# A change to a kernel

A Trainium2 kernel in raw Bass for eight cores. Each change is traced through the code before it is run; then its result is given, and at the end why.

## The inputs

From the reference program:

~~~python
D_MODEL = 1024
BATCH = 1
SEQ = 1024
DEPTH = 1
CHUNK = 64
CONV_DIM = 512
CONV_GROUPS = 8
CONV_WIDTH = 31
N_HEADS = 8
N_KV_HEADS = 2
HEAD_DIM = 64
GQA = N_HEADS // N_KV_HEADS
Q_DIM = N_HEADS * HEAD_DIM
KV_DIM = N_KV_HEADS * HEAD_DIM
MIX_DIM = CONV_DIM + Q_DIM
IN_DIM = 2 * CONV_DIM + Q_DIM + 2 * KV_DIM
WINDOW = 128
WINDOW_CHUNKS = WINDOW // CHUNK
BAND = WINDOW_CHUNKS * CHUNK
D_FF = 2816
N_SUB = 3
RES_WEIGHTS = (0.5, 1.0, 0.5)
EPS = 1e-6
NEG_INF = -1e30
kernel_name = "hymba_conformer_swa_sink_alibi_macaron"
_drawn_inputs = setup_inputs
def setup_inputs(seed: int = 0) -> dict:
    key = jax.random.key(seed)
    ks = jax.random.split(key, 20)
    f32 = jnp.float32
    def nrm(k, shape, fan_in):
        return jax.random.normal(k, shape, f32) * (fan_in ** -0.5)
    return {
        "x": jax.random.normal(ks[0], (BATCH, SEQ, D_MODEL), f32),
        "c": jax.random.normal(ks[1], (BATCH, D_MODEL), f32),
        "ada_w": nrm(ks[2], (DEPTH, D_MODEL, 3 * N_SUB * D_MODEL), D_MODEL),
        "ada_b": 0.01 * jax.random.normal(ks[3], (DEPTH, 3 * N_SUB * D_MODEL), f32),
        "norm_pre": 1.0 + 0.01 * jax.random.normal(ks[4], (DEPTH, N_SUB, D_MODEL), f32),
        "norm_post": 1.0 + 0.01 * jax.random.normal(ks[5], (DEPTH, N_SUB, D_MODEL), f32),
        "ffn1_w_gate": nrm(ks[6], (DEPTH, D_MODEL, D_FF), D_MODEL),
        "ffn1_w_up": nrm(ks[7], (DEPTH, D_MODEL, D_FF), D_MODEL),
        "ffn1_w_down": nrm(ks[8], (DEPTH, D_FF, D_MODEL), D_FF),
        "ffn2_w_gate": nrm(ks[9], (DEPTH, D_MODEL, D_FF), D_MODEL),
        "ffn2_w_up": nrm(ks[10], (DEPTH, D_MODEL, D_FF), D_MODEL),
        "ffn2_w_down": nrm(ks[11], (DEPTH, D_FF, D_MODEL), D_FF),
        "mix_w_in": nrm(ks[12], (DEPTH, D_MODEL, IN_DIM), D_MODEL),
        "conv_w": nrm(ks[13], (DEPTH, CONV_WIDTH, 1, CONV_DIM), CONV_WIDTH),
        "conv_b": 0.01 * jax.random.normal(ks[14], (DEPTH, CONV_DIM), f32),
        "conv_ln_g": 1.0 + 0.01 * jax.random.normal(ks[15], (DEPTH, CONV_DIM), f32),
        "conv_ln_b": 0.01 * jax.random.normal(ks[16], (DEPTH, CONV_DIM), f32),
        "attn_sinks": jax.random.normal(ks[17], (DEPTH, N_HEADS), f32),
        "mix_w_out": nrm(ks[18], (DEPTH, MIX_DIM, D_MODEL), MIX_DIM),
    }
def setup_inputs(seed=0):
    import zlib
    import numpy as np
    out = dict(_drawn_inputs(seed))
    spreads = {}
    factors = {'ada_b': 4.024,
     'norm_pre': 7.872,
     'norm_post': 8.0,
     'conv_b': 64.0,
     'conv_ln_g': 64.0,
     'conv_ln_b': 64.0,
     'attn_sinks': 8.0}
    for name, (base, spread) in spreads.items():
        noise = np.random.default_rng([zlib.crc32(name.encode()), seed]).standard_normal(out[name].shape)
        drawn = base * np.exp(spread * noise) if base else spread * noise
        out[name] = __import__('jax').numpy.asarray(drawn.astype(out[name].dtype))
    for name, factor in factors.items():
        out[name] = (out[name] * factor).astype(out[name].dtype)
    return out
~~~

## The kernel

This version passes the check below. Parts that the changes do not touch are left out, as marked.

~~~python
import numpy as np
import concourse.bass as bass
import concourse.mybir as mybir
from contextlib import ExitStack
from concourse.bass_utils import run_bass_kernel_spmd
F32, F32R = mybir.dt.float32, mybir.dt.float32r
ALU, ACT, AX = mybir.AluOpType, mybir.ActivationFunctionType, mybir.AxisListType
N_CORES = 8
P = 128
SEQ, D = 1024, 1024
KT = D // P
OWN = SEQ // N_CORES
CH = 64
HALO = CH
FF = 2816
NF = FF // P
NU = FF // (2 * P)
CONV, TAPS = 512, 31
CT = CONV // P
NH, HD = 8, 64
EPS = 1e-6
# ... lines 22 to 27 left out
TOK = (HALO + OWN, HALO + OWN, OWN)
# ... lines 29 to 38 left out
DIAGS = 24
ADA = KT // 2
ROW_MODS = {0: (0, 1, 2, 3), 5: (0, 1, 2, 3), 6: (2, 3), 7: (0, 1, 2, 3), 8: (0, 1, 2, 3)}
PAIR = 2 * P
# ... lines 43 to 85 left out
DVE_ADAS = [b for b in STREAM if b[0] == "ada" and b not in PE_ADAS]
HALVED = (("gu", 0), ("gu", 1))
EARLY = ("g2", 1, 0)
def build_program():
# ... lines 90 to 96 stand in the diff
    dn_d = [ext(f"dn{i}", [NF // 2, P, BLK]) for i in range(2)]
    in_d, out_d = ext("w_in", [NT // 2, P, BLK]), ext("w_out", [KT // 2, P, BLK])
    y_d = ext("y", [OWN, D], "ExternalOutput")
    ctx = ExitStack()
    def sb(name, shape, dt=F32):
        return ctx.enter_context(nc.sbuf_tensor(name, shape, dt))
    def sem(name):
        return ctx.enter_context(nc.semaphore(name))
    with ctx:
        raw = sb("raw", [P, RAW, BLK])
        w_hi, w_lo = sb("w_hi", [P, WS, BLK], F32R), sb("w_lo", [P, WS, BLK], F32R)
        h = sb("h", [P, KT * 2 * TOK[0]], F32R)
        act = sb("act", [P, 2 * 4 * P], F32R)
        x_own, x_halo = sb("x_own_sb", [P, D]), sb("x_halo_sb", [P, D])
# ... lines 111 to 116 stand in the diff
        silu_c = sb("silu_c", [P, D])
        silu_pad, tanh_col = sb("silu_pad", [P, KT, 32]), sb("tanh_col", [P, KT])
        silu_col = silu_pad[:, :, 0]
        mod_rows = silu_c[:, :]
        c_row = gate_b[0:1, :]
        gB, uB = sb("gB", [P, TOK[0]]), sb("uB", [P, TOK[0]])
        gs, us = sb("gs", [P, TOK[0]]), sb("us", [P, TOK[0]])
        th, sg, a_f = sb("th", [P, 2 * P]), sb("sg", [P, 2 * P]), sb("a_f", [P, 2 * P])
# ... lines 125 to 130 stand in the diff
        q_buf = hf_buf[:, 0:512].rearrange("p (c g t) -> p c g t", c=2, g=4)
        v_tok = hf_buf[:, 512:768].rearrange("p (c d) -> p c d", c=2)
        k_buf, v_buf = gB, uB
# ... lines 134 to 140 stand in the diff
        amul, gcol = sb("amul", [P, 3, KT]), sb("gcol", [P, 3, KT])
        ssq, root = sb("ssq", [P, 6, 2]), sb("root", [P, 6, 2])
        var, newt = sb("var", [P, 6, 2]), sb("newt", [P, 6, 2])
        half_ssq, mean0 = sb("half_ssq", [P, 3, 2]), sb("mean0", [P, 3])
        eps_col, loaded = sb("eps_col", [P, 1]), sb("loaded", [P, 8])
        sm = sb("sm", [P, 7, NH])
        maskadd = sb("maskadd", [P, 1])
        MX, NEGM, DIFF, SUMS, ES, DEN, RDEN = range(7)
        pgu = ctx.enter_context(nc.psum_tensor("pgu", [P, 4 * 512], F32))
        py = ctx.enter_context(nc.psum_tensor("py", [P, D], F32))
        ph = ctx.enter_context(nc.psum_tensor("ph", [P, D], F32))
        def bank(n):
            return pgu[:, n * 512:(n + 1) * 512]
        def h_view(s):
            return h[:, 0:KT * 2 * TOK[s]].rearrange("p (k c) -> p k c", k=KT)
        T = TOK[0]
        def act1(f):
            return hf_buf[:, (f % 4) * T:(f % 4 + 1) * T]
# ... lines 159 to 168 left out
        first_row = xn[:, 0:2 * PAIR].rearrange("p (i n) -> p i n", i=2)
        mod_bank = (ph, py, py, ph)
        mod_cols = (ph[:, 768:768 + KT], py[:, 512:512 + KT], py[:, 512:512 + KT], ph[:, 768:768 + KT])
        raw_in = [sem(f"raw_in{i}") for i in range(RAW)]
        c_in, cols_in, x_in, xh_in = sem("c_in"), sem("cols_in"), sem("x_in"), sem("xh_in")
        y_out = sem("y_out")
        const_r, dist_r, iota_r, lnh_r = sem("const_r"), sem("dist_r"), sem("iota_r"), sem("lnh_r")
        c_mm, thc_r, silu_r = sem("c_mm"), sem("thc_r"), sem("silu_r")
        thcol_r, silucol_r = sem("thcol_r"), sem("silucol_r")
# ... lines 178 to 184 stand in the diff
        half_r, mean0_r = sem("half_r"), sem("mean0_r")
        gB_r, uB_r, th_r = sem("gB_r"), sem("uB_r"), sem("th_r")
        g_sum, sg_r, u_sum, a_r = sem("g_sum"), sem("sg_r"), sem("u_sum"), sem("a_r")
# ... lines 188 to 194 stand in the diff
        tapd_r, tapp_r, tap_mm = sem("tapd_r"), sem("tapp_r"), sem("tap_mm")
        conv_v, conv_a = sem("conv_v"), sem("conv_a")
        vt_mm, vt_r = sem("vt_mm"), sem("vt_r")
        s_mm, s_r, mx_r, p_r, pn_r = sem("s_mm"), sem("s_r"), sem("mx_r"), sem("p_r"), sem("pn_r")
        pT_mm, pTa_r, pTv_r, o_mm = sem("pT_mm"), sem("pTa_r"), sem("pTv_r"), sem("o_mm")
        o_hi_r, o_lo_r = sem("o_hi_r"), sem("o_lo_r")
        mean_mm, cen_r, sq_r, var_mm = sem("mean_mm"), sem("cen_r"), sem("sq_r"), sem("var_mm")
        lroot_r, yn_r, lth_r, lf_r, c_hi_r, c_lo_r = sem("lroot_r"), sem("yn_r"), sem("lth_r"), sem("lf_r"), sem("c_hi_r"), sem("c_lo_r")
        out_mm, laf_r = sem("out_mm"), sem("laf_r")
        act_self, dve_self, pool_self = sem("act_self"), sem("dve_self"), sem("pool_self")
# ... lines 205 to 218 left out
        def diag_by(n):
            by = POOL_DIAG[:n + 1]
            return (tapp_r, sum(by)) if by[n] else (tapd_r, n + 1 - sum(by))
# ... lines 222 to 227 stand in the diff
        def t_bank(s, jj):
            if s == 0 and jj >= 2:
                return py[:, (jj - 2) * 512:(jj - 1) * 512]
            return bank(jj if s else jj + 2)
# ... lines 232 to 251 left out
        block = ctx.enter_context(nc.Block())
        @block.sync
        def _(sp):
# ... lines 255 to 261 stand in the diff
                if n >= RAW:
                    old = STREAM[n - RAW]
                    if old[0] == "ada":
                        if old in PE_ADAS:
                            sp.wait_ge(row_mm, PE_ADAS.index(old) + 1)
                        else:
                            sp.wait_ge(ada_used, 2 * (DVE_ADAS.index(old) + 1))
                    elif old[:2] == ("dn", 0):
                        sp.wait_ge(*used(old))
                    else:
                        wait_split(sp, old)
                dst, landed, _ = raw_at(b)
                sp.dma_start(dst, sources[b[0]](b)).then_inc(landed, 16)
            for n in range(2):
                d = slice(n * D // 2, (n + 1) * D // 2)
                sp.wait_ge(x1_r, 3 + n)
                sp.dma_start(y_d[:, d], x_own[:, d]).then_inc(y_out, 16)
            sp.wait_ge(y_out, 32)
        @block.gpsimd
        def _(pool):
            one = Chain(pool, pool_self)
# ... lines 283 to 298 left out
            def tap_diags(first, end):
                for n in range(first, end):
# ... lines 301 to 307 left out
                    nc.gpsimd.tensor_scalar(tapd[:, n % DIAGS, :], ident[:, :], tap_of(n), None, ALU.mult).then_inc(tapp_r, 1)
            tap_diags(0, PE_TAPS)
            pool.wait_ge(yn_r, 1)
            for ct in range(CT):
                last = nc.gpsimd.tensor_scalar(ybuf[:, P * ct:P * (ct + 1)], cacc[:, ct, :], lng_col[:, ct:ct + 1],
                                               lnb_col[:, ct:ct + 1], ALU.mult, ALU.add)
            last.then_inc(laf_r, 1)
        @block.scalar
        def _(a):
            one = Chain(a, act_self)
            act_fn = nc.scalar.activation
            def split_hi(b, first=0, end=BLK):
                src, landed, count = raw_at(b)
                a.wait_ge(landed, count)
# ... lines 322 to 332 stand in the diff
                if n >= 2:
                    a.wait_ge(col_mm, n - 1)
                act_fn(first_row[:, n % 2, :], first_at(n)[0], ACT.Copy).then_inc(row_r, 1)
            def group_rows(g):
# ... lines 337 to 341 left out
                width = PAIR * len(GROUPS[g])
                act_fn(mod_rows[:, 0:width], mod_bank[g][:, 0:width], ACT.Copy).then_inc(grp_r, 1)
            def load_table(fn):
                n = next(loads)
                act_fn(loaded[:, n:n + 1], eps_col[:, :], fn)
            def pre_norm(s):
                if s == 0:
                    a.wait_ge(const_r, 1)
# ... lines 350 to 364 stand in the diff
                n, T = 4 * s + jj, TOK[s]
                a.wait_ge(t_mm, n + 1)
                a.wait_ge(mods_r, mods_at(3 * s + 1, 2 * jj))
                if n >= 2:
                    a.wait_ge(h_lo_r, n - 1)
                for i in range(2):
                    j = 2 * jj + i
                    last = act_fn(hf[:, n % 2, i * T:(i + 1) * T], t_bank(s, jj)[:, i * T:(i + 1) * T], ACT.Identity,
                                  bias=modcol[:, 3 * s, j:j + 1], scale=amul[:, s, j:j + 1])
                one(last)
                act_fn(h_view(s)[:, 2 * jj:2 * jj + 2, 0:T],
                       hf[:, n % 2, 0:2 * T].rearrange("p (i t) -> p i t", i=2), ACT.Copy).then_inc(h_hi_r, 1)
            def ffn1():
                for f in range(NF):
# ... lines 379 to 385 left out
                    act_fn(gB[:, :], G[:, T:2 * T], ACT.Copy).then_inc(gB_r, 1)
# ... lines 387 to 389 left out
                    act_fn(th[:, 0:T], gs[:, :], ACT.Tanh, scale=0.5).then_inc(th_r, 1)
# ... lines 391 to 395 left out
                    act_fn(uB[:, :], up[:, T:2 * T], ACT.Copy).then_inc(uB_r, 1)
# ... lines 397 to 399 left out
            def act2_hi(f):
                a.wait_ge(a2_mm, f + 1)
                if f >= 2:
                    a.wait_ge(down_mm, NF // 2 + f - 2)
                act_fn(act2(f)[:, 0:2 * P], bank(2 + f % 2)[:, 0:2 * P], ACT.Copy).then_inc(act2_hi_r, 1)
            def ffn2():
                for f in range(NU):
# ... lines 407 to 416 left out
                    act_fn(th[:, :], bank(f % 2)[:, 0:2 * P], ACT.Tanh, scale=0.5).then_inc(th2_r, 1)
                    if f == GATE2:
                        gate(2)
                load_table(ACT.Sqrt)
                act2_hi(NU - 1)
            def gate(s):
                a.wait_ge(gb_mm, s + 1)
                if s:
# ... lines 425 to 430 stand in the diff
                    act_fn(sbuf_s[:, d], py[:, d], ACT.Square, accum_out=half_ssq[:, s, n:n + 1]).then_inc(half_r, 1)
                a.wait_ge(half_r, 2 * s + 2)
                a.wait_ge(mean0_r, s + 1)
# ... lines 434 to 447 stand in the diff
            first_copy(2)
            h_hi(0, 1)
            h_hi(0, 2)
# ... lines 451 to 464 left out
            def tile(ti):
# ... lines 466 to 469 left out
                own = HALO if kind == "q" else 0
                act_fn(tB[:, ti % 2, own:], bank(ti % 4)[:, T + own:2 * T], ACT.Copy,
                       scale=float(HD) ** -0.5 if kind == "q" else 1.0).then_inc(tB_r, 1)
                if kind == "b":
# ... lines 474 to 476 left out
                    act_fn(th[:, 0:T], gs[:, :], ACT.Tanh, scale=0.5).then_inc(pth_r, 1)
            def tap_diags(first, end):
                for n in range(first, end):
# ... lines 480 to 485 left out
                    act_fn(tapd[:, n % DIAGS, :], ident[:, :], ACT.Copy,
                           scale=tap_of(n)).then_inc(tapd_r, 1)
            done = 0
            for ti in range(GLU):
# ... lines 490 to 495 left out
                done = min(done + 3, DIAGS)
# ... lines 497 to 508 left out
            act_fn(ybuf[:, 0:512], cacc[:, :, :].rearrange("p c t -> p (c t)"), ACT.Square).then_inc(sq_r, 1)
            tile(GLU + 2)
            a.wait_ge(var_mm, 1)
            act_fn(ln_root[:, :], ph[:, 640:768], ACT.Sqrt, bias=eps_col[:, :], scale=1.0 / CONV).then_inc(lroot_r, 1)
# ... lines 513 to 518 left out
            for ct in range(CT):
                last = act_fn(ybuf[:, 512 + P * ct:512 + P * (ct + 1)], cacc[:, ct, :], ACT.Tanh,
                              bias=lnb_col[:, ct:ct + 1], scale=lng_col[:, ct:ct + 1])
            last.then_inc(lth_r, 1)
            a.wait_ge(vt_mm, 1)
            act_fn(v_tok[:, :, :], ph[:, 256:512].rearrange("p (c d) -> p c d", c=2), ACT.Copy).then_inc(vt_r, 1)
            a.wait_ge(lf_r, 1)
            act_fn(mix_c[:, :, 0:OWN], ybuf[:, 512:1024].rearrange("p (c t) -> p c t", c=CT),
                   ACT.Copy).then_inc(c_hi_r, 1)
            split_hi(("g2", 0, 0))
            for kv in range(2):
                heads = slice(4 * kv, 4 * kv + 4)
                a.wait_ge(mx_r, kv + 1)
                for i in range(4 * kv, 4 * kv + 4):
                    act_fn(s_view[:, i, :], s_view[:, i, :], ACT.Exp, bias=sm[:, NEGM, i:i + 1],
                           accum_out=sm[:, SUMS, i:i + 1])
                act_fn(sm[:, ES, heads], sm[:, DIFF, heads], ACT.Exp).then_inc(p_r, 1)
            load_table(ACT.Sqrt)
            a.wait_ge(pT_mm, 1)
            act_fn(pT[:, 0:512], bank(2), ACT.Copy).then_inc(pTa_r, 1)
            a.wait_ge(o_mm, 1)
            act_fn(mix_a[:, :, 0:OWN].rearrange("p g (c t) -> p c g t", c=2),
                   bank(0).rearrange("p (c g t) -> p c g t", c=2, g=4), ACT.Copy).then_inc(o_hi_r, 1)
# ... lines 542 to 550 left out
        def _(dve):
            one = Chain(dve, dve_self)
            TTo, TS, STT = nc.vector.tensor_tensor, nc.vector.tensor_scalar, nc.vector.scalar_tensor_tensor
            def split_lo(b):
                dve.wait_ge(hi_r, split_at(b))
                hi, lo = split_of(b)
                TTo(lo, raw_at(b)[0], hi.bitcast(F32), ALU.subtract).then_inc(lo_r, 1)
            def split_lo_half(b, half):
                at = slice(half * D, (half + 1) * D)
                dve.wait_ge(hi_r, split_at(b) - 1 + half)
                hi, lo = split_of(b)
                TTo(lo[:, at], raw_at(b)[0][:, at], hi[:, at].bitcast(F32), ALU.subtract).then_inc(lo_r, 1)
            def ada(b, r):
                src, landed, count = raw_at(b)
# ... lines 565 to 568 left out
                STT(half, half, 1.0, silu_c[:, :], ALU.mult, ALU.mult,
                    accum_out=modacc[:, m, j:j + 1]).then_inc(ada_used, 1)
# ... lines 571 to 576 left out
            def modulation(m, first, end, group=None):
                s, part, at = m // 3, m % 3, slice(first, end)
# ... lines 579 to 583 left out
                elif m == 0:
                    dve.wait_ge(col_mm, end // 2)
                    sums = first_at(first // 2)[1]
                else:
                    dve.wait_ge(ada_used, 2 * (DVE_ADAS.index(("ada", ADA * m + (end - 1) // 2)) + 1))
# ... lines 589 to 592 left out
                if part == 1:
                    one(ins)
                    ins = STT(amul[:, s, at], modcol[:, m, at], 1.0, of(NPRE + KT * s),
                              ALU.add, ALU.mult)
                if part == 2:
                    one(ins)
                    ins = STT(gcol[:, s, at], modcol[:, m, at], RES[s], of(NPOST + KT * s), ALU.mult, ALU.mult)
                ins.then_inc(mods_r, 1)
            def gate_diag(s):
                dve.wait_ge(mods_r, mods_at(3 * s + 2))
                for j in range(KT):
                    last = TS(gate_buf[s][:, j * P:(j + 1) * P], ident[:, :], gcol[:, s, j:j + 1], None, ALU.mult)
# ... lines 605 to 614 stand in the diff
                def middle(self):
                    dve.wait_ge(dve_self, self.at)
                    self.at = one.mark(STT(self.t, self.y, self.v, self.y, ALU.mult, ALU.mult))
                def end(self):
                    dve.wait_ge(dve_self, self.at)
                    self.at = one.mark(STT(self.y, self.t, 3.0, self.y, ALU.subtract, ALU.mult))
                def ready(self):
                    dve.wait_ge(dve_self, self.at)
                def all(self):
                    self.middle()
                    self.end()
                    self.ready()
            def first_norms():
                dve.wait_ge(ssq_r, 1)
                own = InverseNorm(r_x, 0, 0)
                dve.wait_ge(ssqh_r, 1)
                halo = InverseNorm(r_x, 0, 1)
# ... lines 632 to 641 stand in the diff
                dve.wait_ge(t_mm, n + 1)
                dve.wait_ge(mods_r, mods_at(3 * s + 1, 2 * jj))
                if n >= 2:
                    dve.wait_ge(h_lo_r, n - 1)
                for i in range(2):
                    j = 2 * jj + i
                    last = TS(hf[:, n % 2, i * T:(i + 1) * T], t_bank(s, jj)[:, i * T:(i + 1) * T],
                              amul[:, s, j:j + 1], modcol[:, 3 * s, j:j + 1], ALU.mult, ALU.add)
                one(last)
                input_at[n] = one.mark(nc.vector.tensor_copy(
                    h_view(s)[:, 2 * jj:2 * jj + 2, 0:T], hf[:, n % 2, 0:2 * T].rearrange("p (i t) -> p i t", i=2)))
            def h_lo(s, jj):
                n, T = 4 * s + jj, TOK[s]
                if INPUT_BY[s][jj] == "V":
                    dve.wait_ge(dve_self, input_at[n])
# ... lines 657 to 659 left out
                TTo(hv[:, :, T:2 * T], hf[:, n % 2, 0:2 * T].rearrange("p (i t) -> p i t", i=2),
                    hv[:, :, 0:T].bitcast(F32), ALU.subtract).then_inc(h_lo_r, 1)
# ... lines 662 to 666 left out
            def ffn1():
                late = []
                for f in range(NF):
# ... lines 670 to 672 left out
                    TTo(gs[:, :], G[:, 0:T], gB[:, :], ALU.add).then_inc(g_sum, 1)
# ... lines 674 to 682 left out
                    STT(sg[:, 0:T], th[:, 0:T], 1.0, gs[:, :], ALU.add, ALU.mult).then_inc(sg_r, 1)
                    dve.wait_ge(uB_r, f + 1)
                    TTo(us[:, :], up[:, 0:T], uB[:, :], ALU.add).then_inc(u_sum, 1)
# ... lines 686 to 689 left out
                    STT(act1(f), us[:, :], 0.5, sg[:, 0:T], ALU.mult, ALU.mult).then_inc(a_r, 1)
                    for b, r in halves[-1:]:
                        ada(b, r)
            def act2_lo(f):
                dve.wait_ge(act2_hi_r, f + 1)
                at = act2(f)
                TTo(at[:, 2 * P:4 * P], bank(2 + f % 2)[:, 0:2 * P], at[:, 0:2 * P].bitcast(F32),
                    ALU.subtract).then_inc(act2_lo_r, 1)
            def ffn2():
                for f in range(NU):
# ... lines 700 to 709 left out
                    STT(sg[:, :], th[:, :], 1.0, gate_up[:, 0:2 * P], ALU.add, ALU.mult).then_inc(sg2_r, 1)
# ... lines 711 to 713 left out
                    STT(a_f[:, :], sg[:, :], 0.5, gate_up[:, 2 * P:4 * P], ALU.mult, ALU.mult).then_inc(a2_r, 1)
                act2_lo(NU - 1)
            def residual(s):
                dve.wait_ge(gb_r, s + 1)
                for n in range(2):
                    d = slice(n * 512, (n + 1) * 512)
                    dve.wait_ge(half_r, 2 * s + n + 1)
                    if n == 0:
                        TS(mean0[:, s:s + 1], half_ssq[:, s, 0:1], 1.0 / D, EPS, ALU.mult, ALU.add).then_inc(mean0_r, 1)
                    at = one.mark(TTo(xn[:, d], py[:, d], gate_b[:, d], ALU.mult))
                dve.wait_ge(mean0_r, s + 1)
                dve.wait_ge(ssq_r, 2 * s + 2)
                InverseNorm(r_y, 2 * s + 1, 0, halves=s).all()
                dve.wait_ge(dve_self, at)
                parts = 2 if s == 2 else 1
                for n in range(parts):
                    d = slice(n * D // parts, (n + 1) * D // parts)
# ... lines 731 to 761 stand in the diff
                TS(cols[:, LNG:LNG + CT], cols[:, LNG:LNG + CT], -0.25, None, ALU.mult)
                TS(cols[:, LNB:LNB + CT], cols[:, LNB:LNB + CT], 0.5, None, ALU.mult).then_inc(lnh_r, 1)
# ... lines 764 to 770 stand in the diff
                nc.vector.tensor_copy(dist[:, 0, HALO:P], dist[:, 1, HALO:P]).then_inc(dist_r, 1)
            dve.wait_ge(thcol_r, 1)
            dve.wait_ge(const_r, 1)
            STT(silu_col[:, :], tanh_col[:, :], 1.0, cols[:, CCOL:CCOL + KT], ALU.add, ALU.mult).then_inc(silucol_r, 1)
            constants()
            dve.wait_ge(thc_r, 1)
            STT(silu_c[:, :], ybuf[:, :], 1.0, pgu[:, 0:D], ALU.add, ALU.mult).then_inc(silu_r, 1)
            dve.wait_ge(silu_r, 1)
# ... lines 779 to 796 left out
            h_lo(0, 3)
            for half in range(2):
                split_lo_half(HALVED[1], half)
# ... lines 800 to 806 stand in the diff
            dve.wait_ge(lnh_r, 1)
            dve.wait_ge(dist_r, 1)
            chain = [0, 0]
            def conv_tap(ct, tap):
                src = u_buf[:, ct, HALO - TAPS + 1 + tap:HALO - TAPS + 1 + tap + OWN]
# ... lines 812 to 819 left out
                else:
                    dve.wait_ge(dve_self, chain[tap % 2])
                    ins = STT(to, src, wt, to, ALU.mult, ALU.add)
                chain[tap % 2] = one.mark(ins)
                if tap == TAPS - 1:
                    dve.wait_ge(dve_self, one.n)
                    TTo(cacc[:, ct, :], cacc[:, ct, :], codd[:, :], ALU.add).then_inc(conv_v, 1)
            def tile(ti):
# ... lines 828 to 831 left out
                if kind == "b":
                    TTo(gs[:, :], b[:, 0:T], lo, ALU.add).then_inc(tile_r, 1)
                elif kind == "a":
                    TTo(us[:, :], b[:, 0:T], lo, ALU.add).then_inc(tile_r, 1)
# ... lines 836 to 838 left out
                    TS(u_buf[:, j, 0:HALO], u_buf[:, j, 0:HALO], valid, None, ALU.mult).then_inc(u_r, 1)
                elif kind in "kv":
                    TTo((k_buf if kind == "k" else v_buf)[:, :], b[:, 0:T], lo, ALU.add).then_inc(tile_r, 1)
                else:
                    own = slice(HALO, T)
                    STT(q_buf[:, :, j, :], b[:, own].rearrange("p (c t) -> p c t", c=2), float(HD) ** -0.5,
                        lo[:, own].rearrange("p (c t) -> p c t", c=2), ALU.mult, ALU.add).then_inc(tile_r, 1)
            taps = [(ct, tap) for ct in CONV_DVE for tap in range(TAPS)]
            done = 0
# ... lines 848 to 885 left out
            dve.wait_ge(gb_mm, 2)
            nc.vector.tensor_copy(gate_b[:, :], py[:, :]).then_inc(gb_r, 1)
# ... lines 888 to 890 left out
            STT(ybuf[:, 512:1024], ybuf[:, 512:1024], 1.0, ybuf[:, 0:512], ALU.add, ALU.mult).then_inc(lf_r, 1)
# ... lines 892 to 901 left out
            TTo(mix_c[:, :, OWN:2 * OWN], ybuf[:, 512:1024].rearrange("p (c t) -> p c t", c=CT),
                mix_c[:, :, 0:OWN].bitcast(F32), ALU.subtract).then_inc(c_lo_r, 1)
            for kv in range(2):
# ... lines 905 to 908 left out
                dve.wait_ge(dve_self, scores_at)
# ... lines 910 to 912 left out
                TTo(sm[:, DIFF, heads], sink, mx, ALU.subtract).then_inc(mx_r, 1)
# ... lines 914 to 923 left out
            nc.vector.tensor_copy(pT[:, 512:1024], bank(3)).then_inc(pTv_r, 1)
# ... lines 925 to 937 left out
        def _(pe):
            mm = nc.tensor.matmul
            def transposes(s):
                T = TOK[s]
# ... lines 942 to 958 stand in the diff
                    pe.wait_ge(landed, count)
                    for k in tiles:
                        last = mm(ph[0:1, i * PAIR:(i + 1) * PAIR], silu_col[:, k:k + 1], src[:, k * PAIR:(k + 1) * PAIR],
                                  start=k == 0, stop=k == KT - 1)
                    if k == KT - 1:
                        last.then_inc(row_mm, 1)
            def group_mm(g, blocks):
# ... lines 966 to 972 stand in the diff
                    last.then_inc(row_mm, 1)
# ... lines 974 to 980 stand in the diff
                pe.wait_ge(landed, count)
                if n >= 2:
                    pe.wait_ge(mods_r, mods_at(1, 2 * (n - 2)))
                for k in range(KT):
                    q = slice(32 * (k % 4), 32 * (k % 4) + 32)
                    last = mm(first_at(n)[0][q, :], silu_pad[:, k, :], src[:, k * PAIR:(k + 1) * PAIR],
# ... lines 987 to 994 left out
            def first_unit(n, *chunks):
                hi, lo = split_of(("gu", 0))
                pe.wait_ge(silu_r, 1)
                pe.wait_ge(lo_r, n + 1)
                for jj in chunks:
                    pe.wait_ge(h_lo_r, jj + 1)
                    last = project(bank(n), 0, hi[:, n * D:(n + 1) * D], lo[:, n * D:(n + 1) * D],
                                   range(2 * jj, 2 * jj + 2))
# ... lines 1003 to 1008 stand in the diff
                first_cols(0)
                first_cols(1)
                first_rows(2)
# ... lines 1012 to 1018 left out
            def project(dst, s, whi, wlo, tiles=range(KT), own=False):
                hv = h_view(s)
                for k in tiles:
                    w = slice(k * P, (k + 1) * P)
                    at, h_k, h_hi = dst[:, 0:2 * T], hv[:, k, :], hv[:, k, 0:T]
                    to = dst[:, 0:T]
                    if own:
                        at, h_k = (x.rearrange("p (c t) -> p c t", c=2)[:, :, HALO:T] for x in (at, h_k))
# ... lines 1027 to 1049 left out
            def rows_out(tiles, first, stop, done=None):
# ... lines 1051 to 1058 left out
                if not stop:
                    last.then_inc(done, 1)
            def halves(b):
                return [[x[:, r * D:(r + 1) * D] for x in split_of(b)] for r in range(2)]
            def dn_half(f):
                src, landed, count = raw_at(("dn", 0, f // 2))
                pe.wait_ge(landed, count)
                return src[:, (f % 2) * D:(f % 2 + 1) * D]
            def own_rows(f):
                w = dn_half(f)
                pe.wait_ge(a_r, f + 1)
                for n in range(2):
                    d = slice(n * 512, (n + 1) * 512)
                    last = mm(py[:, d], act1(f)[:, HALO:T], w[:, d], start=f == 0, stop=f == NF - 1)
                    if f == NF - 1:
                        last.then_inc(py_mm, 1)
                if f % 2 and f < NF - 1:
# ... lines 1076 to 1086 stand in the diff
                b = ("dn", 1, f)
                wait_split(pe, b)
                pe.wait_ge(act2_lo_r, f + 1)
                at = act2(f)
                rows_out([(at[:, r * P:(r + 1) * P], at[:, (2 + r) * P:(3 + r) * P], *halves(b)[r]) for r in range(2)],
                         f == 0, f == NU - 1, down_mm)
            def gate(s):
                pe.wait_ge(gdiag_r, s + 1)
                for first in range(0, D, PAIR):
                    d = slice(first, first + PAIR)
                    last = mm((pgu, py, ph)[s][:, d], ones[:, :], gate_buf[s][:, d], start=True, stop=True)
                last.then_inc(gb_mm, 1)
            def ffn1():
                for f in range(1, NF):
# ... lines 1101 to 1103 left out
                            halo_rows(f - 3)
                        own_rows(f - 2)
                own_rows(NF - 2)
                pe.wait_ge(u_sum, NF - 1)
# ... lines 1108 to 1117 stand in the diff
                    pe.wait_ge(act2_lo_r, f - 1)
                for r in range(2):
                    last = nc.tensor.transpose(bank(2 + f % 2)[:, r * P:(r + 1) * P], a_f[:, r * P:(r + 1) * P], ident[:, :])
# ... lines 1121 to 1153 left out
            pe.wait_ge(c_in, 16)
            for n in range(2):
                last = mm(bank(n), ones[0:1, :], c_row[:, n * 512:(n + 1) * 512], start=True, stop=True)
            last.then_inc(c_mm, 1)
# ... lines 1158 to 1166 stand in the diff
                if ti % 2 == 0:
                    wait_split(pe, b)
                if ti >= 4:
                    pe.wait_ge(tile_r, ti - 3)
                hi, lo = (x[:, (ti % 2) * D:(ti % 2 + 1) * D] for x in split_of(b))
                project(bank(ti % 4), 1, hi, lo, own=TILES[ti][0] == "q").then_inc(proj_mm, 1)
# ... lines 1173 to 1244 left out
            for kv in range(2):
                rows = slice(kv * HD, (kv + 1) * HD)
# ... lines 1247 to 1262 left out
            for kv in range(2):
                pe.wait_ge(pTv_r if kv else pTa_r, 1)
                for c in range(2):
                    at = (4 * kv + 2 * c) * P
# ... lines 1267 to 1276 left out
def kernel(x, c, ada_w, ada_b, norm_pre, norm_post, ffn1_w_gate, ffn1_w_up, ffn1_w_down,
# ... lines 1278 to 1280 left out
        return np.asarray(v, dtype=np.float32)
# ... lines 1282 to 1305 left out
    for kind, j in TILES:
        at = starts[kind](j)
        order += [np.arange(s, s + P // len(at)) for s in at]
    shared["w_in"] = pairs(feature_tiles(arr(mix_w_in)[0][:, np.concatenate(order)]))
    rows = []
    for kt in range(KT):
        at = [kt * P] if kt < CT else [CONV + (kt - 4) * HD, CONV + kt * HD]
        rows += [np.arange(s, s + P // len(at)) for s in at]
    shared["w_out"] = pairs(arr(mix_w_out)[0][np.concatenate(rows)].reshape(KT, P, D))
    head = np.array([[4 * kv + 2 * g + hh for kv in range(2) for _ in range(2) for g in range(2)] for hh in range(2)])
    sink = arr(attn_sinks)[0][np.repeat(head, CH, axis=0)]
    const = np.concatenate([columns(arr(ada_b)[0]), columns(arr(norm_pre)[0]), columns(arr(norm_post)[0]),
                            columns(arr(conv_w)[0]), columns(conv_b), columns(conv_ln_g), columns(conv_ln_b), sink], axis=1)
    c_cols = columns(arr(c).reshape(D))
    tokens = arr(x)[0]
    maps = []
    for n in range(N_CORES):
# ... lines 1323 to 1329 stand in the diff
    res = run_bass_kernel_spmd(_PROGRAM["nc"], maps, core_ids=list(range(N_CORES)))
    return np.concatenate([r["y"] for r in res.results], axis=0).reshape(np.shape(x))
~~~

## The check

Each version is built for the chip and then run in the instruction-level simulator with its race detector on. The run must end, and the outputs must be finite and agree with the reference within bounds. A version can fail by a data race, a semaphore race, a deadlock, NaN or inf, wrong values, a read of memory that it has not written, or a refusal by the build. The simulator fills memory that was never written with NaN and refuses most reads of bytes that still belong to an earlier tile.

## Change 1, to the kernel above

~~~diff
--- before.py
+++ after.py
@@ -90,7 +90,7 @@
     nc = bass.Bass("TRN2", target_bir_lowering=False)
     def ext(name, shape, kind="ExternalInput"):
         return nc.dram_tensor(name, shape, F32, kind=kind).ap()
-    x_own_d, x_halo_d = ext("x_own", [OWN, D]), ext("x_halo", [HALO, D])
+    x_own_d, x_halo_d = ext("x_own", [OWN, D]), ext("x_halo", [P, D // 2])
     c_d, cols_d = ext("c_row", [1, D]), ext("cols", [P, NCOLS])
     ada_d = ext("ada", [4 * NM, P, BLK])
     gu_d, g2_d = ext("gu", [NF, P, BLK]), ext("g2", [NU, 2, P, BLK])
@@ -111,6 +111,7 @@
         work = sb("work", [P, 3 * D])
         xn = work[:, 0:D]
         ybuf, sbuf_s = work[:, D:2 * D], work[:, 2 * D:3 * D]
+        gate_h, yh = ybuf[:, 0:D // 2], ybuf[:, D // 2:D]
         tapd = work[:, :].rearrange("p (n k) -> p n k", n=DIAGS)
         gate_b = sb("gate_b", [P, D])
         pT = xn
@@ -125,6 +126,7 @@
         hf_buf = sb("hf_buf", [P, 2 * 2 * TOK[0]])
         hf = hf_buf[:, :].rearrange("p (n t) -> p n t", n=2)
         tB = sb("tB", [P, 2, TOK[0]])
+        xh = x_halo[:, 0:D // 2]
         u_buf = x_halo[:, 0:CT * (HALO + OWN)].rearrange("p (c t) -> p c t", c=CT)
         codd, ln_root = x_halo[:, 768:768 + OWN], x_halo[:, 896:896 + OWN]
         cacc = sb("cacc", [P, CT, OWN])
@@ -134,7 +136,8 @@
         ln_r, ln_var = sb("ln_r", [P, OWN]), sb("ln_var", [P, OWN])
         dist = sb("dist", [P, 2, P])
         slopes = sb("slopes", [P, 4])
-        ident, ones, fold = sb("ident", [P, P]), sb("ones", [P, P]), sb("fold", [P, HALO])
+        ident, ones, fold = sb("ident", [P, P]), sb("ones", [P, P]), sb("fold", [P, P])
+        hats = tB[:, :, 0:P]
         cols = sb("cols_sb", [P, NCOLS])
         modacc, modcol = sb("modacc", [P, NM, KT]), sb("modcol", [P, NM, KT])
         r_x, r_y = sb("r_x", [P, 2]), sb("r_y", [P, 2])
@@ -178,7 +181,7 @@
         row_mm, row_r, col_mm, grp_r = sem("row_mm"), sem("row_r"), sem("col_mm"), sem("grp_r")
         ada_used, mods_r = sem("ada_used"), sem("mods_r")
         hi_r, lo_r = sem("hi_r"), sem("lo_r")
-        ssq_r, ssqh_r, rx_r, xhat_r, xhath_r = sem("ssq_r"), sem("ssqh_r"), sem("rx_r"), sem("xhat_r"), sem("xhath_r")
+        ssq_r, ssqh_r, xhat_r, xhath_r = sem("ssq_r"), sem("ssqh_r"), sem("xhat_r"), sem("xhath_r")
         t_mm, h_hi_r, h_lo_r = sem("t_mm"), sem("h_hi_r"), sem("h_lo_r")
         gate_mm, up_mm, g2_mm, down_mm = sem("gate_mm"), sem("up_mm"), sem("g2_mm"), sem("down_mm")
         halo_mm, py_mm = sem("halo_mm"), sem("py_mm")
@@ -188,7 +191,7 @@
         th2_r, sg2_r, a2_r, a2_mm, act2_hi_r, act2_lo_r = (
             sem("th2_r"), sem("sg2_r"), sem("a2_r"), sem("a2_mm"), sem("act2_hi_r"), sem("act2_lo_r"))
         gdiag_r, gb_mm, gb_r = sem("gdiag_r"), sem("gb_mm"), sem("gb_r")
-        yh_r, fold_mm = sem("yh_r"), sem("fold_mm")
+        hsq_r, hs_mm, gh_r = sem("hsq_r"), sem("hs_mm"), sem("gh_r")
         x1_r, x1h_r = sem("x1_r"), sem("x1h_r")
         proj_mm, tB_r, tile_r = sem("proj_mm"), sem("tB_r"), sem("tile_r")
         pth_r, u_r = sem("pth_r"), sem("u_r")
@@ -222,6 +225,10 @@
         def raw_at(b):
             n = AT[b]
             return raw[:, n % RAW, :], raw_in[n % RAW], 16 * (n // RAW + 1)
+        def group_at(g, i):
+            return (i + 2) % 4 if g == 0 else i
+        def halo_sum(n):
+            return bank(2)[:, 508 + n:509 + n]
         def first_at(n):
             at = 512 * (n % 2)
             return ph[:, at:at + PAIR], ph[:, at + PAIR:at + PAIR + 2]
@@ -255,7 +262,7 @@
             sp.dma_start(c_row[:, :], c_d).then_inc(c_in, 16)
             sp.dma_start(cols[:, :], cols_d).then_inc(cols_in, 16)
             sp.dma_start(x_own[:, :], x_own_d).then_inc(x_in, 16)
-            sp.dma_start(x_halo[0:HALO, :], x_halo_d).then_inc(xh_in, 16)
+            sp.dma_start(xh, x_halo_d).then_inc(xh_in, 16)
             sources = {"ada": lambda b: ada_d[b[1]], "gu": lambda b: gu_d[b[1]], "g2": lambda b: g2_d[b[1], b[2]],
                        "dn": lambda b: dn_d[b[1]][b[2]], "in": lambda b: in_d[b[1]], "out": lambda b: out_d[b[1]]}
             for n, b in enumerate(STREAM):
@@ -322,11 +329,14 @@
                 if WN[b] >= WS:
                     a.wait_ge(*used(WEIGHTS[WN[b] - WS]))
                 act_fn(split_of(b)[0][:, first:end], src[:, first:end], ACT.Copy).then_inc(hi_r, 1)
-            def sum_sq(n, src, col, rows, done):
-                total = ssq[0:rows, n, col:col + 1]
-                one(act_fn(sbuf_s[0:rows, :], src, ACT.Square, accum_out=total))
-                act_fn(root[0:rows, n, col:col + 1], total, ACT.Sqrt, bias=eps_col[0:rows, :],
-                       scale=1.0 / D).then_inc(done, 1)
+            def sum_sq(n):
+                one(act_fn(sbuf_s[:, :], x_own[:, :], ACT.Square, accum_out=ssq[:, n, 0:1]))
+                act_fn(root[:, n, 0:1], ssq[:, n, 0:1], ACT.Sqrt, bias=eps_col[:, :], scale=1.0 / D).then_inc(ssq_r, 1)
+            def halo_sq(n, src):
+                act_fn(sbuf_s[:, 0:D // 2], src, ACT.Square, accum_out=ssq[:, n, 1:2]).then_inc(hsq_r, 1)
+            def halo_root(n):
+                a.wait_ge(hs_mm, n + 1)
+                act_fn(root[:, n, 1:2], halo_sum(n), ACT.Sqrt, bias=eps_col[:, :], scale=1.0 / D).then_inc(ssqh_r, 1)
             loads = iter(range(8))
             def first_copy(n):
                 a.wait_ge(row_mm, n + 1)
@@ -350,15 +360,12 @@
                     a.wait_ge(x_in, 16)
                 else:
                     a.wait_ge(x1_r, s)
-                sum_sq(2 * s, x_own[:, :], 0, P, ssq_r)
+                sum_sq(2 * s)
                 if s < 2:
                     a.wait_ge(*((x1h_r, 1) if s else (xh_in, 16)))
-                    sum_sq(2 * s, x_halo[0:HALO, :], 1, HALO, ssqh_r)
+                    halo_sq(2 * s, xh)
+                    halo_root(2 * s)
                 load_table(ACT.Tanh)
-            def first_hats():
-                a.wait_ge(rx_r, 1)
-                act_fn(ybuf[:, :], x_own[:, :], ACT.Copy, scale=r_x[:, 0:1]).then_inc(xhat_r, 1)
-                act_fn(sbuf_s[0:HALO, :], x_halo[0:HALO, :], ACT.Copy, scale=r_x[0:HALO, 1:2]).then_inc(xhath_r, 1)
             def h_hi(s, jj):
                 if INPUT_BY[s][jj] == "V":
                     return
@@ -425,6 +432,13 @@
                     a.wait_ge(x1_r, s)
                 act_fn(gate_b[:, :], (pgu[:, 0:2 * 512], py[:, :], ph[:, :])[s], ACT.Copy).then_inc(gb_r, 1)
             def post_norm(s):
+                if s == 0:
+                    for n in range(2):
+                        at = slice(n * HALO, (n + 1) * HALO)
+                        last = act_fn(gate_h[at, :], pgu[at, n * 512:(n + 1) * 512], ACT.Copy)
+                    last.then_inc(gh_r, 1)
+                    a.wait_ge(halo_mm, 1)
+                    halo_sq(1, ph[:, 0:512])
                 for n in range(2):
                     d = slice(n * 512, (n + 1) * 512)
                     a.wait_ge(py_mm, 2 * s + n + 1)
@@ -434,14 +448,12 @@
                 act_fn(root[:, 2 * s + 1, 0:1], half_ssq[:, s, 1:2], ACT.Sqrt, bias=mean0[:, s:s + 1],
                        scale=1.0 / D).then_inc(ssq_r, 1)
                 if s == 0:
-                    a.wait_ge(fold_mm, 2)
-                    sum_sq(1, pgu[0:HALO, 2 * 512:4 * 512], 1, HALO, ssqh_r)
+                    halo_root(1)
             a.wait_ge(cols_in, 16)
             act_fn(tanh_col[:, :], cols[:, CCOL:CCOL + KT], ACT.Tanh, scale=0.5).then_inc(thcol_r, 1)
             a.wait_ge(c_mm, 1)
             act_fn(ybuf[:, :], pgu[:, 0:D], ACT.Tanh, scale=0.5).then_inc(thc_r, 1)
             pre_norm(0)
-            first_hats()
             for n in range(2):
                 first_copy(n)
             h_hi(0, 0)
@@ -605,10 +617,11 @@
                 last.then_inc(gdiag_r, 1)
             class InverseNorm:
                 def __init__(self, dst, n, col, halves=None):
+                    total = halo_sum(n) if col else ssq[:, n, 0:1]
                     at = slice(col, col + 1)
                     self.y, self.v, self.t = dst[:, at], var[:, n, at], newt[:, n, at]
                     if halves is None:
-                        TS(self.v, ssq[:, n, at], 1.0 / D, EPS, ALU.mult, ALU.add)
+                        TS(self.v, total, 1.0 / D, EPS, ALU.mult, ALU.add)
                     else:
                         STT(self.v, half_ssq[:, halves, 1:2], 1.0 / D, mean0[:, halves:halves + 1], ALU.mult, ALU.add)
                     self.at = one.mark(nc.vector.reciprocal(self.y, root[:, n, at]))
@@ -632,10 +645,15 @@
                 own.middle()
                 halo.middle()
                 own.end()
-                dve.wait_ge(dve_self, halo.at)
-                STT(halo.y, halo.t, 3.0, halo.y, ALU.subtract, ALU.mult).then_inc(rx_r, 1)
+                halo.end()
+                own.ready()
+                own_hat()
+                halo.ready()
+                halo_hat()
             def own_hat():
-                TS(ybuf[:, :], x_own[:, :], r_x[:, 0:1], None, ALU.mult).then_inc(xhat_r, 1)
+                TS(hats[:, 0, :], ident[:, :], r_x[:, 0:1], None, ALU.mult).then_inc(xhat_r, 1)
+            def halo_hat():
+                TS(hats[:, 1, :], ident[:, :], r_x[:, 1:2], None, ALU.mult).then_inc(xhath_r, 1)
             input_at = [0] * 12
             def h_full(s, jj):
                 n, T = 4 * s + jj, TOK[s]
@@ -731,31 +749,22 @@
                     STT(x_own[:, d], xn[:, d], r_y[:, 0:1], x_own[:, d], ALU.mult, ALU.add).then_inc(x1_r, 1)
             def second_input():
                 dve.wait_ge(ssqh_r, 2)
-                halo = InverseNorm(r_y, 1, 1)
-                dve.wait_ge(x1_r, 1)
-                TTo(xn[0:HALO, :], pgu[0:HALO, 2 * 512:4 * 512], gate_b[0:HALO, :], ALU.mult)
-                halo.all()
-                STT(x_halo[0:HALO, :], xn[0:HALO, :], r_y[0:HALO, 1:2], x_halo[0:HALO, :], ALU.mult,
-                    ALU.add).then_inc(x1h_r, 1)
+                InverseNorm(r_y, 1, 1).all()
+                STT(xh, yh, r_y[:, 1:2], xh, ALU.mult, ALU.add).then_inc(x1h_r, 1)
                 dve.wait_ge(ssq_r, 3)
                 InverseNorm(r_x, 2, 0).all()
-                dve.wait_ge(fold_mm, 2)
                 own_hat()
                 dve.wait_ge(ssqh_r, 3)
                 InverseNorm(r_x, 2, 1).all()
-                for n in range(2):
-                    d = slice(n * D // 2, (n + 1) * D // 2)
-                    TS(sbuf_s[0:HALO, d], x_halo[0:HALO, d], r_x[0:HALO, 1:2], None, ALU.mult).then_inc(xhath_r, 1)
+                halo_hat()
             def third_input():
                 dve.wait_ge(ssq_r, 5)
                 InverseNorm(r_x, 4, 0).all()
                 own_hat()
-            def halo_copy():
+            def halo_gate():
                 dve.wait_ge(halo_mm, 1)
-                dve.wait_ge(gb_mm, 1)
-                for n in range(2):
-                    d = slice(n * 512, (n + 1) * 512)
-                    nc.vector.tensor_copy(ybuf[:, d], ph[:, d]).then_inc(yh_r, 1)
+                dve.wait_ge(gh_r, 1)
+                TTo(yh, ph[:, 0:512], gate_h, ALU.mult)
             def constants():
                 TS(cols[:, NPRE:NPRE + 6 * KT], cols[:, NPRE:NPRE + 6 * KT], -0.5, None, ALU.mult)
                 TS(cols[:, TAPC:TAPC + TAPS * CT], cols[:, TAPC:TAPC + TAPS * CT], 0.5, None, ALU.mult)
@@ -764,7 +773,8 @@
                 dve.wait_ge(lnh_r, 1)
                 dve.wait_ge(iota_r, 2)
                 dve.wait_ge(const_r, 1)
-                TTo(fold[:, :], ident[:, 0:HALO], ident[:, HALO:P], ALU.add)
+                for n in range(2):
+                    TTo(fold[:, n * HALO:(n + 1) * HALO], ident[:, 0:HALO], ident[:, HALO:P], ALU.add)
                 TS(maskadd[:, :], valid, 1.0, NEG, ALU.subtract, ALU.mult)
                 one(STT(dist[:, 1, :], dist[:, 1, :], -1.0, dist[:, 1, :], ALU.mult, ALU.max))
                 TS(dist[:, 0, 0:HALO], dist[:, 1, 0:HALO], valid, maskadd[:, 0:1], ALU.mult, ALU.add)
@@ -800,7 +810,7 @@
             ffn1()
             adas(ADA1[NF - 2])
             split_lo(("in", 2))
-            halo_copy()
+            halo_gate()
             residual(0)
             second_input()
             h_input(1)
@@ -942,17 +952,23 @@
                 pe.wait_ge(xhat_r, s + 1)
                 if s == 1:
                     pe.wait_ge(gb_r, 1)
-                    pe.wait_ge(x1h_r, 1)
-                for jj in range(4):
-                    if s < 2:
-                        pe.wait_ge(xhath_r, (1, 2 + jj // 2)[s])
-                    for i in range(2):
-                        d = slice((2 * jj + i) * P, (2 * jj + i + 1) * P)
-                        if s < 2:
-                            nc.tensor.transpose(t_bank(s, jj)[:, i * T:i * T + HALO], sbuf_s[0:HALO, d],
-                                                ident[0:HALO, 0:HALO])
-                        last = nc.tensor.transpose(t_bank(s, jj)[:, (i + 1) * T - OWN:(i + 1) * T], ybuf[:, d], ident[:, :])
-                    last.then_inc(t_mm, 1)
+                    pe.wait_ge(gh_r, 1)
+                for j in range(KT):
+                    at = (j % 2 + 1) * T
+                    last = mm(t_bank(s, j // 2)[:, at - OWN:at], x_own[:, j * P:(j + 1) * P], hats[:, 0, :], start=True, stop=True)
+                    if s == 2 and j % 2:
+                        last.then_inc(t_mm, 1)
+                if s < 2:
+                    pe.wait_ge(xhath_r, s + 1)
+                    for j in range(KT):
+                        rows = slice(j // 4 * HALO, (j // 4 + 1) * HALO)
+                        last = mm(t_bank(s, j // 2)[:, j % 2 * T:j % 2 * T + HALO], xh[rows, j % 4 * P:(j % 4 + 1) * P],
+                                  hats[rows, 1, rows], start=True, stop=True)
+                        if j % 2:
+                            last.then_inc(t_mm, 1)
+            def halo_total(n):
+                pe.wait_ge(hsq_r, n + 1)
+                mm(halo_sum(n), fold[:, :], ssq[:, n, 1:2], start=True, stop=True).then_inc(hs_mm, 1)
             def row_part(m, blocks, tiles=range(KT)):
                 for i in blocks:
                     src, landed, count = raw_at(("ada", ADA * m + i))
@@ -966,7 +982,7 @@
                 for i in blocks:
                     src, landed, count = raw_at(GROUPS[g][i])
                     pe.wait_ge(landed, count)
-                    dst = mod_bank[g][:, i * PAIR:(i + 1) * PAIR]
+                    dst = mod_bank[g][:, group_at(g, i) * PAIR:(group_at(g, i) + 1) * PAIR]
                     for k in range(KT):
                         q = slice(32 * (k % 4), 32 * (k % 4) + 32)
                         last = mm(dst[q, :], silu_pad[:, k, :], src[:, k * PAIR:(k + 1) * PAIR], start=k < 4, stop=k >= 4)
@@ -974,7 +990,8 @@
             def group_down(g):
                 pe.wait_ge(grp_r, g + 1)
                 for j in range(2 * len(GROUPS[g])):
-                    last = mm(mod_cols[g][:, j:j + 1], mod_rows[:, j * P:(j + 1) * P], ones[:, 0:1], start=True, stop=True)
+                    at = 2 * group_at(g, j // 2) + j % 2
+                    last = mm(mod_cols[g][:, j:j + 1], mod_rows[:, at * P:(at + 1) * P], ones[:, 0:1], start=True, stop=True)
                 last.then_inc(col_mm, 1)
             def first_rows(n):
                 src, landed, count = raw_at(ADA0[n])
@@ -1003,6 +1020,7 @@
                 if jj == 3:
                     last.then_inc((gate_mm, up_mm)[n], 1)
             def start():
+                halo_total(0)
                 first_rows(0)
                 transposes(0)
                 first_rows(1)
@@ -1076,11 +1094,11 @@
                     last.then_inc(down_mm, 1)
             def halo_rows(f):
                 pe.wait_ge(a_r, f + 2)
-                for n in range(2):
-                    d = slice(n * 512, (n + 1) * 512)
-                    for i in range(2):
-                        last = mm(ph[i * HALO:(i + 1) * HALO, d], act1(f + i)[:, 0:HALO], dn_half(f + i)[:, d],
-                                  start=f == 0, stop=f == NF - 2)
+                for i in range(2):
+                    w = dn_half(f + i)
+                    for n in range(2):
+                        last = mm(ph[n * HALO:(n + 1) * HALO, 0:512], act1(f + i)[:, 0:HALO], w[:, n * 512:(n + 1) * 512],
+                                  start=f + i == 0, stop=f + i == NF - 1)
                 if f == NF - 2:
                     last.then_inc(halo_mm, 1)
             def down2(f):
@@ -1108,10 +1126,6 @@
                 gate(0)
                 halo_rows(NF - 2)
                 own_rows(NF - 1)
-                for n in range(2):
-                    pe.wait_ge(yh_r, n + 1)
-                    mm(pgu[0:HALO, (2 + n) * 512:(3 + n) * 512], fold[:, :], ybuf[:, n * 512:(n + 1) * 512],
-                       start=True, stop=True).then_inc(fold_mm, 1)
             def act_rows(f):
                 pe.wait_ge(a2_r, f + 1)
                 if f >= 2:
@@ -1158,9 +1172,12 @@
             pe.wait_ge(silucol_r, 1)
             start()
             ffn1()
-            group_mm(0, range(4))
-            pe.wait_ge(x1_r, 1)
+            group_mm(0, range(0, 2))
+            halo_total(1)
+            pe.wait_ge(x1h_r, 1)
+            group_mm(0, range(2, 4))
             group_mm(1, range(0, 2))
+            halo_total(2)
             transposes(1)
             def tile(ti):
                 b = ("in", ti // 2)
@@ -1323,7 +1340,7 @@
         halo = tokens[n * OWN - HALO:n * OWN] if n else np.zeros((HALO, D), np.float32)
         there = np.full((P, 1), 1.0 if n else 0.0, np.float32)
         maps.append({**shared, "x_own": np.ascontiguousarray(tokens[n * OWN:(n + 1) * OWN]),
-                     "x_halo": np.ascontiguousarray(halo),
+                     "x_halo": np.ascontiguousarray(np.concatenate([halo[:, :D // 2], halo[:, D // 2:]])),
                      "cols": np.ascontiguousarray(np.concatenate([const, there, c_cols], axis=1))})
     if "nc" not in _PROGRAM:
         _PROGRAM["nc"] = build_program()
~~~

### Trace

1. Hunks in order.
 - `x_halo_d` becomes [P, D//2].
 - New views: `gate_h`/`yh` in `ybuf`, `xh` in `x_halo`, `hats` in `tB`. `fold` grows from 64 to 128 columns (256 B per partition).
 - Semaphores: `rx_r`, `yh_r`, `fold_mm` go; `hsq_r`, `hs_mm`, `gh_r` come.
 - Helpers: `group_at`, and `halo_sum(n)` in bank(2) columns 508+n.
 - The sync DMA loads `xh`.
 - ScalarE: `sum_sq` is split, `halo_sq`/`halo_root` are added, `first_hats` goes, `post_norm(0)` copies `gate_h` and squares `ph[:, 0:512]`.
 - VectorE: `InverseNorm` reads `halo_sum`; hats become diagonals; `halo_copy` becomes `halo_gate`; `constants` fills all of `fold`.
 - TensorE: transposes become matmuls with diagonals; `halo_total` is added; group columns rotate; `halo_rows` writes two partition halves of one bank; the fold matmuls go; the main order changes.
 - Host: the halo is stacked in two halves.

2. Shapes. The host stacks features 0:512 on rows 0-63 and 512:1024 on rows 64-127, giving [128, 512], equal to `x_halo_d` and `xh`. `u_buf` spans columns 0:768 of `x_halo`, so it aliases `xh`. It is written in the mixer's `tile`, whose projections the TensorE queue issues after `transposes(1)`, and matmuls complete in program order. That alias closes.

3. Transposition matmuls. For j=0, rows 0:64, lhsT `xh[0:64, 0:128]`, rhs `hats[0:64, 1, 0:64]`, output [128, 64] at column 0. For j=5, rows 64:128, columns 128:256, output at column 192. Own part: j=0 ends at T=192 and starts at 64; j=7 covers 256:384. These match the previous layout. Could row tiles 0 and 64 meet in one bank, which the Trainium skill's PSUM page forbids? j=0..3 go to jj 0,1 and j=4..7 to jj 2,3; under `t_bank` those are different banks for s=0 and s=1. No meeting.

4. Bank 2 at s=0. `halo_total(0)` writes column 508; ScalarE's `halo_root(0)` waits `hs_mm` 1, then increments `ssqh_r`. VectorE's `dve.wait_ge(ssqh_r, 1)` comes before `TS(self.v, total, ...)`, so those two reads are ordered. `transposes(0)` then writes bank 2 after `xhat_r` 1, incremented by `own_hat`, which follows `halo.middle()` and its wait on `halo.at`, a mark placed after that `TS`. Bank 2 is ordered here.

5. `fold` at its first read. Formerly it was read only after ffn1, by the fold matmuls. Now `start()` opens with `halo_total(0)`: `pe.wait_ge(hsq_r, n + 1)`, then `mm(halo_sum(n), fold[:, :], ssq[:, n, 1:2], ...)`. Who writes `fold`? VectorE, in `constants()`: `TTo(fold[:, n * HALO:(n + 1) * HALO], ...)`. The VectorE order is: wait `thcol_r`, wait `const_r`, `STT(... ).then_inc(silucol_r, 1)`, then `constants()`. So `silucol_r` rises before `fold` is written.

6. Does anything else carry the write to TensorE? Its printed waits before the matmul are `c_in` 16, `silucol_r` 1 and `hsq_r` 1. `hsq_r` comes from ScalarE, whose path is `cols_in`, tanh_col, `c_mm`, tanh into `ybuf`, `const_r`, `x_in`, `xh_in`, then `halo_sq`. `c_mm` is TensorE's own; `x_in` and `xh_in` are DMA completions. `const_r` is also waited for by VectorE inside `constants()` before the `fold` writes, and no VectorE line printed increments it; its producer's line is left out, but it cannot stand for `fold`, since VectorE waits on it first. After the `fold` writes the printed VectorE increment is `dist_r`, on the last copy, and no printed TensorE line before the read waits for it. Lines 1121-1153, ahead of the `c_in` wait, are left out. On the printed lines, the write by VectorE and the read by TensorE are unordered: a race. The DMA of x makes a late read likely in time, but timing is not an order.

7. Arithmetic of the sum: fold[k, m] is 1 where k and m agree modulo 64, so out[m] = ssq[m mod 64] + ssq[m mod 64 + 64]; N=1, K=128. Correct if `fold` is ready.

8. `post_norm(0)` against `halo_gate`. ScalarE: `last.then_inc(gh_r, 1)`, `a.wait_ge(halo_mm, 1)`, `halo_sq(1, ph[:, 0:512])`. VectorE: waits `halo_mm` 1 and `gh_r` 1, then `TTo(yh, ph[:, 0:512], gate_h, ALU.mult)`. Both read the same bank of `ph`, on all four quadrants. Is one held behind the other? `gh_r` rises before the Square is issued, and VectorE does not wait for `hsq_r`; ScalarE does not wait for the multiply. The Trainium skill's PSUM page says that two different engines on one bank and quadrant collide, reads against reads included, unless kept apart. Nothing separates them: a bank conflict. By contrast `residual` waits `half_r` before its reads of `py`.

9. `gate_h` halves: rows 0-63 take pgu 0:512, rows 64-127 take 512:1024, matching `halo_rows`, whose n-th half writes partitions 64n. Each half's group starts on its own quadrants (`start=f + i == 0`), so neither clears the other's bits. The accumulation is sound.

10. `group_mm(0, range(0, 2))` uses `group_at` 2 and 3, ph columns 512:1024, the other bank from the one in step 8. Blocks 2 and 3 go to 0:512 after `x1h_r` 1, which follows `ssqh_r` 2 and so the Square; VectorE's multiply precedes that `STT` on its own queue, with waits in between. `group_down` reads at `2 * group_at(g, j // 2) + j % 2`, the same rotation.

11. Own hat at s=1 rewrites `tB`; `transposes(0)` read it long before, and `tile` writes `tB` only after `proj_mm`. No fault there.

12. Ranking: the unordered `fold` read in step 6 is met first, near kernel start, and stands on every schedule as a missing order. The `ph` bank conflict of step 8 follows after ffn1 and falls in the same class. Values and shapes look right otherwise, and no wait cycle was found. The forecast is a data race.

Verdict before the run: it fails with a data race (chance of passing: 5 in 100).

### Result

The version failed with a data race.

~~~text
RaceCondition: Single-core race (core 0)
READ(fold) without proper synchronization with prior op WRITE(fold) which is DVE instruction #6, but this READ is only synchronized with DVE instructions through #1.
Prior Instruction I-1114 : DVE TensorTensor out=[dt.float32@fold_set:[[128, 128], [1, 64]]] in=[dt.float32@ident_set:[[128, 128], [1, 64]], dt.float32@ident_set+64:[[128, 128], [1, 64]]] op=AluOpType.add 
Current Instruction I-2095 :  PE Matmult out=[dt.float32@pgu_set+1532:[[2048, 128], [1, 1]]] in=[dt.float32@ssq_set+1:[[12, 128], [1, 1]], dt.float32@fold_set:[[128, 128], [1, 128]]] start_tensor_calc=True stop_tensor_calc=True tile_size=(128, 128) tile_position=(0, 0)  update:S[hs_mm]++1
~~~

## Trying a fix

Step 6 found it: DVE #6 (I-1114) writes `fold`; PE I-2095 reads it knowing DVE only through #1, `silucol_r`. The repair needs an increment after both `fold` writes: `dist_r`. Step 8's unseparated reads, `transposes(1)` beside `halo_sum(2)` readers, and the `sbuf_s` rewrite get orders too.

~~~diff
--- before.py
+++ after.py
@@ -440,4 +440,5 @@
                     a.wait_ge(halo_mm, 1)
                     halo_sq(1, ph[:, 0:512])
+                    a.wait_ge(hsq_r, 2)
                 for n in range(2):
                     d = slice(n * 512, (n + 1) * 512)
@@ -754,7 +755,7 @@
                 dve.wait_ge(ssq_r, 3)
                 InverseNorm(r_x, 2, 0).all()
-                own_hat()
                 dve.wait_ge(ssqh_r, 3)
                 InverseNorm(r_x, 2, 1).all()
+                own_hat()
                 halo_hat()
             def third_input():
@@ -765,4 +766,5 @@
                 dve.wait_ge(halo_mm, 1)
                 dve.wait_ge(gh_r, 1)
+                dve.wait_ge(hsq_r, 2)
                 TTo(yh, ph[:, 0:512], gate_h, ALU.mult)
             def constants():
@@ -1021,4 +1023,5 @@
                     last.then_inc((gate_mm, up_mm)[n], 1)
             def start():
+                pe.wait_ge(dist_r, 1)
                 halo_total(0)
                 first_rows(0)
~~~

`dist_r` rises on a later VectorE copy than both `fold` writes, and `constants()` needs nothing from the waiting matmul. `hsq_r` 2 comes from the second `halo_sq`, which waits only for `halo_mm`. `halo_total(2)` precedes `transposes(1)`, so the later `own_hat()` closes no cycle. The remaining risk is a fault that the first race hid, in an aliased buffer or a left-out line. Chance of passing: 77 in 100.

The patched version passed the check.

The run confirms that `pe.wait_ge(dist_r, 1)` cures the `fold` race. The patched version was not run on a chip. The wait is wider than needed: it also orders the matmul after the `maskadd` and `dist` writes, which the matmul does not read. The two bank orders and `a.wait_ge(hsq_r, 2)` were not tested alone. The forecast's "waits only for `halo_mm`" is too narrow: `halo_sq(1, ...)` also queues behind the `gate_h` copies.

## Why change 1 failed

The deciding rule is in the Trainium skill's overview: engines run in parallel and synchronise only through semaphores. Before the change, TensorE read `fold` only in the matmuls after ffn1. Each waited `pe.wait_ge(yh_r, n + 1)`, and `yh_r` rose on `halo_copy`'s VectorE copies, issued after `constants()`. A chip could read unfinished `fold` and form wrong halo sums. The waits for x may hide it in time (not run).

The trace in hindsight. The cause was reached: steps 5 and 6 decided it. Step 6 says "the printed VectorE increment is `dist_r`"; `silu_r` is also printed after the `fold` writes, though TensorE waits for it only later, in `first_unit`. Step 6's doubt over left-out lines is settled by the message.

No run reported step 8's `ph` conflict. The patched version waits `hsq_r` 2 before the multiply, so it lacks it.

Step 4 checked bank 2 only at s=0. At s=1 `own_hat` raised `xhat_r` before VectorE read `halo_sum(2)`, and without waiting for ScalarE's read of it in `halo_root(2)`, so `transposes(1)` could write bank 2 during either read: a further conflict, missed by the trace and reported by no run. The patched version moves `own_hat()` after the wait for `ssqh_r` 3 and after VectorE's read.

To carry over. When a change moves the first read of a constant buffer to an earlier point on another engine, check that some wait before the new read covers the instruction that writes the buffer, not merely an earlier instruction of the same engine.
